# A change to a kernel

A Trainium2 kernel in raw Bass. Each change is traced through the code before it is run; then its result is given, and at the end why.

## The inputs

From the reference program:

~~~python
D_MODEL = 1024
BATCH = 1
SEQ = 2048
DEPTH = 1
SSM_HEADS = 16
SSM_HEAD_DIM = 64
SSM_INNER = SSM_HEADS * SSM_HEAD_DIM
SSM_GROUPS = 4
SSM_HEADS_PER_GROUP = SSM_HEADS // SSM_GROUPS
SSM_STATE = 128
SSM_CONV = 4
SSM_CHUNK = 128
SSM_CONV_DIM = SSM_INNER + 2 * SSM_GROUPS * SSM_STATE
ATTN_HEAD_DIM = 64
ATTN_SLOTS = 8
ATTN_PATTERNS = ((128, 1), (512, 4), (2048, 16))
ATTN_GROUPS = len(ATTN_PATTERNS)
ATTN_Q_WIDTH = ATTN_GROUPS * ATTN_SLOTS * ATTN_HEAD_DIM
ATTN_KV_WIDTH = ATTN_SLOTS * ATTN_HEAD_DIM
ATTN_BLOCK = 128
SC_WIDTH = 512
SC_CONV = 3
N_BRANCH = 3
NORM_EPS = 1e-6
SPLITS = (
    SSM_INNER,
    SSM_CONV_DIM,
    SSM_HEADS,
    ATTN_Q_WIDTH,
    ATTN_KV_WIDTH,
    ATTN_KV_WIDTH,
    ATTN_KV_WIDTH,
    SC_WIDTH,
    SC_WIDTH,
    SC_WIDTH,
    SC_WIDTH,
    N_BRANCH * D_MODEL,
)
IN_WIDTH = sum(SPLITS)
SPLIT_OFFSETS = tuple(int(o) for o in np.cumsum(SPLITS)[:-1])
kernel_name = "hybrid_ssd_dilated_attn_shortconv"
def setup_inputs(seed: int = 0) -> dict:
    key = jax.random.key(seed)
    ks = jax.random.split(key, 16)
    def nrm(k, shape, scale):
        return jax.random.normal(k, shape, jnp.float32) * scale
    x = nrm(ks[0], (BATCH, SEQ, D_MODEL), 1.0)
    norm_pre = 1.0 + nrm(ks[1], (DEPTH, D_MODEL), 0.05)
    norm_post = 1.0 + nrm(ks[2], (DEPTH, D_MODEL), 0.05)
    w_in = nrm(ks[3], (DEPTH, D_MODEL, IN_WIDTH), D_MODEL ** -0.5)
    ssm_conv_w = nrm(ks[4], (DEPTH, SSM_CONV, SSM_CONV_DIM), SSM_CONV ** -0.5)
    ssm_conv_b = nrm(ks[5], (DEPTH, SSM_CONV_DIM), 0.01)
    dt0 = jnp.exp(jax.random.uniform(ks[6], (DEPTH, SSM_HEADS), jnp.float32,
                                     math.log(1e-3), math.log(1e-1)))
    dt_bias = dt0 + jnp.log(-jnp.expm1(-dt0))
    a_log = jnp.log(jax.random.uniform(ks[7], (DEPTH, SSM_HEADS), jnp.float32, 1.0, 16.0))
    d_skip = 1.0 + nrm(ks[8], (DEPTH, SSM_HEADS), 0.05)
    ssm_norm = 1.0 + nrm(ks[9], (DEPTH, SSM_INNER), 0.05)
    sc_conv_w = nrm(ks[10], (DEPTH, SC_CONV, SC_WIDTH), SC_CONV ** -0.5)
    p_ssm = nrm(ks[11], (DEPTH, SSM_INNER, D_MODEL), SSM_INNER ** -0.5)
    p_attn = nrm(ks[12], (DEPTH, ATTN_KV_WIDTH, D_MODEL), ATTN_KV_WIDTH ** -0.5)
    p_sc = nrm(ks[13], (DEPTH, SC_WIDTH, D_MODEL), SC_WIDTH ** -0.5)
    w_out = nrm(ks[14], (DEPTH, D_MODEL, D_MODEL), D_MODEL ** -0.5)
    return {"x": x, "norm_pre": norm_pre, "norm_post": norm_post, "w_in": w_in,
            "ssm_conv_w": ssm_conv_w, "ssm_conv_b": ssm_conv_b, "dt_bias": dt_bias,
            "a_log": a_log, "d_skip": d_skip, "ssm_norm": ssm_norm, "sc_conv_w": sc_conv_w,
            "p_ssm": p_ssm, "p_attn": p_attn, "p_sc": p_sc, "w_out": w_out}
def setup_inputs(seed=0):
    import zlib
    import numpy as np
    out = dict(_drawn_inputs(seed))
    spreads = {}
    factors = {'ssm_conv_b': 6.037, 'd_skip': 9.164}
    for name, (base, spread) in spreads.items():
        noise = np.random.default_rng([zlib.crc32(name.encode()), seed]).standard_normal(out[name].shape)
        drawn = base * np.exp(spread * noise) if base else spread * noise
        out[name] = __import__('jax').numpy.asarray(drawn.astype(out[name].dtype))
    for name, factor in factors.items():
        out[name] = (out[name] * factor).astype(out[name].dtype)
    return out
~~~

## The kernel

This version passes the check below. Parts that the changes do not touch are left out, as marked.

~~~python
from contextlib import ExitStack
import concourse.bass as bass
from concourse import mybir
F32 = mybir.dt.float32
F32R = mybir.dt.float32r
ALU = mybir.AluOpType
ACT = mybir.ActivationFunctionType
P = 128
SEQ, DM = 2048, 1024
KC = DM // P
TILES = SEQ // P
BANK = 512
SPANS = SEQ // BANK
HEADS, HDIM, GROUPS, STATE = 16, 64, 4, 128
SSM = HEADS * HDIM
# ... lines 16 to 18 left out
KV = SLOTS * HDIM
PAIR = 2 * HDIM
OUT_W = HDIM + 1
# ... lines 22 to 25 left out
C_XBC = C_Z + SSM
C_DT = C_XBC + SSM + 2 * GROUPS * STATE
# ... lines 28 to 33 left out
class Scope:
    def __init__(self, nc, stack):
        self.nc, self.stack = nc, stack
        self.cleared = []
    def sb(self, name, shape, dt=F32):
        return self.stack.enter_context(self.nc.sbuf_tensor(name, shape, dt))
    def ps(self, name, shape, dt=F32):
        return self.stack.enter_context(self.nc.psum_tensor(name, shape, dt))
    def sem(self, name):
        return self.stack.enter_context(self.nc.semaphore(name))
    def cleared_sem(self, name):
        self.cleared.append(self.nc.alloc_semaphore(name=name))
        return self.cleared[-1]
    def clear(self):
        self.nc.clear_and_free_semaphores(self.cleared)
# ... lines 49 to 51 left out
def wait_alone(eng, sem, value, carrier):
    eng.wait_ge(sem, value)
    eng.sem_inc(carrier, 1)
def projection_stage(nc, w, d, h, wt, v, ident, eps):
    pairs = {"z": SSM // P // 2, "xbc": (C_DT - C_XBC) // P // 2, "q0": KV // P // 2, "q1": KV // P // 2,
# ... lines 57 to 62 left out
    with ExitStack() as stack:
        s = Scope(nc, stack)
        cleared, cleared_sems = s.cleared_sem, lambda name, n: [s.cleared_sem(f"{name}{i}") for i in range(n)]
# ... lines 66 to 77 left out
        squared = raw[:, 1].rearrange("p c n -> p (c n)")
        dt_raw = work[:HEADS, 0]
        t0, t1, t2, t3 = (work[:, 1, j * TILES * HEADS:(j + 1) * TILES * HEADS] for j in range(4))
        ps_dt, ps_cs, ps_last = (acc[:, 1, at:at + TILES * HEADS] for at in (2 * BANK, 3 * BANK, 3 * BANK + TILES * HEADS))
        x_loaded, pre_loaded = cleared_sems("n_x_loaded", 4), cleared("n_pre_loaded")
        summed, std_made, rstd_made, hi_made, id_zero, id_ready, eps_ready = (
            cleared("n_" + n) for n in ("summed", "std_r", "rstd_r", "hi_r", "id_zero", "id_ready", "eps_ready"))
        scaled = cleared("n_scaled")
        h_made = cleared("n_h_made")
        tr_made = cleared("n_tr_made")
        lo_made = cleared("n_lo_made")
        raw_loaded = cleared_sems("p_raw_loaded", 2)
        consts_loaded = cleared("p_consts_loaded")
        hi_ready = cleared("p_hi_ready")
        carried_v = cleared("p_carried_v")
        carried = cleared("p_carried")
# ... lines 94 to 97 left out
        conv_step = cleared("p_conv_step")
        q_hi_made = cleared("p_q_hi_r")
        hi_stored, lo_stored = cleared_sems("p_hi_stored", 2), cleared_sems("p_lo_stored", 2)
# ... lines 101 to 107 stand in the diff
        def tile_of(n, part, half):
            return h[half][:, bass.ds(n - TILES // 2 * half, 1), part].rearrange("p o c t -> p (o c) t")
        with nc.Block() as block:
            @block.sync
            def _(sp):
                def load(slot, use, col):
                    sp.wait_ge(w_made[slot], use + 1)
                    sp.dma_start(raw[:, slot], w["w_in"][0, :, bass.ds(col, P)].rearrange("(c p) n -> p c n", p=P)
# ... lines 116 to 119 left out
                sp.dma_start(w_pre[:], w["norm_pre"][0:1, :].to_broadcast([P, DM])).then_inc(pre_loaded, 16)
# ... lines 121 to 124 left out
                with sp.Fori(0, TILES // 4 - 1) as i:
                    for k in range(4):
                        n = 4 * i + 4 + k
                        sp.wait_ge(scaled, n + 1)
                        sp.dma_start(x_sb[:, k], w["x"][0, bass.ds(n * P, P), :]).then_inc(x_loaded[k], 16)
                sp.wait_ge(summed, TILES)
# ... lines 131 to 149 left out
                with sp.Fori(0, SC // P) as f:
# ... lines 151 to 154 left out
                gates_done = pairs["gates"] // 3
                run("gates", C_MERGE, 0, gates_done)
                sp.wait_ge(sc_done, SC // P + 1)
                sp.dma_start(dt_raw, d["dt"][0:HEADS, :]).then_inc(dt_loaded, 16)
                for to, of in ((bias_b, "dt_bias"), (alog_b, "a_log"), (v["dskip"], "d_skip")):
                    sp.dma_start(to[:], w[of][0:1, :].to_broadcast([P, HEADS])).then_inc(dt_loaded, 16)
                run("gates", C_MERGE, gates_done)
                load(1, n_pairs, C_MERGE)
                load(0, n_pairs + 1, C_MERGE + P)
# ... lines 164 to 169 stand in the diff
            def _(pool):
                for k in range(2):
                    pool.sem_inc(w_made[k], 1)
                pool.sem_inc(h_made, 2)
                pool.memset(eps[:], EPS).then_inc(eps_ready, 1)
                pool.memset(ident[:], 0.0).then_inc(id_zero, 1)
                pool.wait_ge(id_zero, 1)
                pool.affine_select(out=ident[:], in_=ident[:], compare_op=ALU.not_equal, fill=1.0, base=0,
# ... lines 178 to 182 left out
                def split(slot, use, n):
                    pool.wait_ge(raw_loaded[slot], 16 * use + 16)
                    wait_alone(pool, acc_made[slot], use + 1, carried)
# ... lines 186 to 200 left out
                pool.tensor_copy(w_hi[:, 2], raw[:, 1]).then_inc(first_made, 1)
                pool.wait_ge(first_made, 1)
                pool.tensor_tensor(w_lo[:, 2], raw[:, 1], w_hi[:, 2], ALU.subtract)
            @block.tensor
            def _(pe):
# ... lines 206 to 223 left out
                def product(slot, use, spans=SPANS):
                    pe.wait_ge(w_made[slot], use + 2)
                    pe.wait_ge(acc_taken[slot], use + 1)
                    for t in range(spans):
                        last = span_of(slot, t)
                    last.then_inc(acc_made[slot], 1)
# ... lines 230 to 233 left out
                for t in range(SPANS):
                    for q in range(4):
                        if 4 * t + 4 + q < TILES:
# ... lines 237 to 240 left out
                last.then_inc(acc_made[0], 1)
                with pe.Fori(0, base["gates"]) as i:
                    product(1, i)
# ... lines 244 to 250 stand in the diff
                        pe.wait_ge(dt_loaded, 64)
                        pe.wait_ge(turn, 2)
                        for c in range(TILES):
                            last = pe.transpose(ps_dt[:, c * HEADS:(c + 1) * HEADS], dt_raw[:, c * P:(c + 1) * P],
                                                ident[:HEADS, :HEADS])
                        last.then_inc(turn, 1)
                    if third == 1:
# ... lines 258 to 261 left out
            def _(act):
# ... lines 263 to 269 left out
                def root(n, k):
                    at = slice(k, k + 1)
                    act.wait_ge(summed, n + 1)
                    act.activation(std[:, at], ssum[:, at], ACT.Sqrt, bias=eps[:], scale=1.0 / DM).then_inc(std_made, 1)
                def scale(n, k):
                    at = slice(k, k + 1)
                    act.wait_ge(rstd_made, n + 1)
                    act.wait_ge(h_made, n + 1)
                    act.activation(x_scaled[:, k % 2], x_sb[:, k], ACT.Identity, scale=rstd[:, at]).then_inc(scaled, 1)
# ... lines 279 to 365 left out
                for third in range(3):
# ... lines 367 to 372 left out
                    if third == 0:
                        act.wait_ge(turn, 5)
                        act.activation(t1, t1, ACT.Exp, scale=-1.0).then_inc(turn, 1)
                        act.wait_ge(turn, 7)
                        act.activation(t3, t2, ACT.Ln).then_inc(turn, 1)
                        act.activation(alog_b[:], alog_b[:], ACT.Exp).then_inc(turn, 1)
                    if third == 1:
                        act.wait_ge(turn, 17)
                        act.activation(v["ecs"][:], ps_cs, ACT.Exp).then_inc(turn, 1)
                        act.activation(v["elast"][:], ps_last, ACT.Exp).then_inc(turn, 1)
                        act.wait_ge(turn, 20)
                        act.activation(t1, t0, ACT.Exp).then_inc(turn2, 1)
# ... lines 385 to 387 left out
            def _(dve):
# ... lines 389 to 396 left out
                def invert(n, k):
                    at = slice(k, k + 1)
                    dve.wait_ge(std_made, n + 1)
                    dve.reciprocal(rstd[:, at], std[:, at]).then_inc(rstd_made, 1)
# ... lines 401 to 422 left out
                with dve.Fori(0, pairs["xbc"]) as i:
                    for k in range(2):
# ... lines 425 to 428 left out
                        dve.tensor_scalar(work[:, k], acc[:, slot], cw[:, bass.ds(b, 1), 3].rearrange("p o -> p o"),
                                          cb[:, bass.ds(b, 1)], ALU.mult, ALU.add).then_inc(conv_step, 1)
# ... lines 431 to 437 left out
                for g, (_, r) in enumerate(PATTERNS):
                    with dve.Fori(0, pairs["q0"]) as i:
                        for k in range(2):
                            slot, use, n = 1 - k, base[f"q{g}"] + i + k, 2 * g + i
                            if g == 0:
                                dve.wait_ge(conv_taken, 2 * 2 * pairs["xbc"] // 2 + 2)
# ... lines 444 to 467 left out
                tt, ts, stt = dve.tensor_tensor, dve.tensor_scalar, dve.scalar_tensor_tensor
# ... lines 469 to 471 left out
                tt(chunked(t0), chunked(ps_dt), every(bias_b[:]), ALU.add).then_inc(turn, 1)
# ... lines 473 to 475 left out
                ts(t2, t1, 1.0, None, ALU.add).then_inc(turn, 1)
                dve.wait_ge(turn, 9)
                ts(t2, t2, -1.0, None, ALU.add).then_inc(turn, 1)
                dve.wait_ge(turn, 10)
                ts(v["dt"][:], t2, 0.0, None, ALU.is_equal).then_inc(turn, 1)
                dve.wait_ge(turn, 11)
                tt(t3, t3, v["dt"][:], ALU.add)
                tt(t2, t2, v["dt"][:], ALU.add).then_inc(turn, 1)
                dve.wait_ge(turn, 12)
                dve.reciprocal(t2, t2)
                tt(t3, t3, t1, ALU.mult).then_inc(turn, 1)
                dve.wait_ge(turn, 13)
                tt(t3, t3, t2, ALU.mult).then_inc(turn, 1)
# ... lines 489 to 492 left out
                dve.wait_ge(turn, 19)
                dve.tensor_copy(v["cs"][:], ps_cs).then_inc(turn2, 1)
                dve.wait_ge(turn2, 1)
# ... lines 496 to 501 stand in the diff
    raw, w_hi, w_lo = wt["raw"], wt["w_hi"], wt["w_lo"]
    dt, cs, ecs, elast, wdec, tri, dskip = (v[n] for n in ("dt", "cs", "ecs", "elast", "wdec", "tri", "dskip"))
    with ExitStack() as stack:
        s = Scope(nc, stack)
        xbc_t = wt["work"][:].rearrange("p k (b t) -> p k b t", t=P)
        z_t = s.sb("s_zt", [P, 2, KC, P])
        x_tok, xdec, xd, sdec, state, yg, y, sq, yn = (
# ... lines 509 to 526 stand in the diff
        x_transposed, b_transposed, cb_ready, z_transposed = (
# ... lines 528 to 535 stand in the diff
        y_made = s.sem("s_y_made")
        decay_made = s.sem("s_decay_made")
        fall_made = s.sem("s_fall_made")
# ... lines 539 to 550 left out
        def spread(ap, n, width=HDIM):
            return ap.unsqueeze(2).to_broadcast([P, n, width])
        with nc.Block() as block:
            @block.sync
            def _(sp):
                def load_chunk(c, k, first=False):
                    at = bass.ds(c * P, P)
# ... lines 558 to 563 stand in the diff
                        "(c p) n -> p c n", p=P)).then_inc(raw_loaded, 16)
                def store_item(i, j):
                    sp.wait_ge(item_taken, ITEMS * i + j + 2)
                    sp.dma_start(d["gates"][bass.ds(3 * i + j // 2, 1), :, HALF + j % 2 * BANK:HALF + (j % 2 + 1) * BANK
                                            ].rearrange("o p t -> p (o t)"), g_out[:, j % 2]
                                 ).then_inc(g_stored[j % 2], 16)
                def chunks(i, last):
                    for k in range(2):
                        c = 2 * i + k
                        if not (last and k):
                            sp.wait_ge(y_made, 4 * c + 8)
                            load_chunk(c + 1, 1 - k)
# ... lines 576 to 587 stand in the diff
                    chunks(i, False)
                chunks(PAIRS - 1, True)
                sp.wait_ge(stored, 16 * TILES + 16)
                for j in range(2):
# ... lines 592 to 600 stand in the diff
                    pool.tensor_copy(w_hi[:, slot], raw[:, 0]).then_inc(w_hi_made, 1)
                    pool.wait_ge(w_hi_made, u)
                    pool.tensor_tensor(w_lo[:, slot], raw[:, 0], w_hi[:, slot], ALU.subtract).then_inc(w_made, 1)
                def chunks(i, last):
                    for k in range(2):
                        c = 2 * i + k
                        at = bass.ds(c * HEADS, HEADS)
# ... lines 608 to 615 stand in the diff
                        wait_alone(pool, update_made, c + 1, carried)
                        pool.tensor_tensor(heads(xdec[:]), heads(x_tok[:]), spread(wdec[:, at], HEADS), ALU.mult
                                           ).then_inc(xdec_ready, 1)
                        pool.wait_ge(gated, c + 1)
                        pool.tensor_tensor(heads(xd[:]), heads(x_tok[:]), spread(dskip[:], HEADS), ALU.mult
# ... lines 621 to 623 left out
                        elif not last:
                            split(3 * i + 3, 2)
                            split(3 * i + 4, 0)
# ... lines 627 to 633 stand in the diff
            @block.tensor
            def _(pe):
                pe.sem_inc(y_made, 8)
# ... lines 637 to 640 left out
                with pe.Fori(0, PAIRS) as i:
                    for k in range(2):
                        c = 2 * i + k
                        b_t, c_t = xbc_t[:, k, 8:12], xbc_t[:, k, 12:16]
                        def gates(half):
                            j, part = 3 * k + half // 2, half % 2
                            slot, first = (j // 2 + 2) % 3, 4 * (j % 2)
# ... lines 648 to 651 left out
                            for b in range(4 * part, 4 * part + 4):
                                hi, lo = (h[:, first:first + 4, q, b] for q in range(2))
                                pe.matmul(acc_tiled, w_hi[:, slot, b], hi, start=b == 0, stop=False)
                                pe.matmul(acc_tiled, w_hi[:, slot, b], lo, start=False, stop=False)
# ... lines 656 to 668 stand in the diff
                            for j in range(4):
                                at = slice(j * HDIM, (j + 2) * HDIM)
                                pe.matmul(flat_y[:, g % 2, at], mix[:, g % 2, j], xdt[:, g * GW + j * HDIM:
                                          g * GW + (j + 2) * HDIM], start=True, stop=True)
                            pe.matmul(ps_y[:, g % 2, 1], c_t[:, g], state[:, g * GW:(g + 1) * GW], start=True,
                                      stop=True).then_inc(y_made, 1)
                        pe.wait_ge(loaded[k], 16 * i + 16)
                        pe.wait_ge(gated, c + 1)
                        for b in range(KC):
                            last = pe.transpose(ps_x[:, b * P:(b + 1) * P], xbc_t[:, k, b], ident[:])
                        last.then_inc(x_transposed, 1)
                        pe.wait_ge(out_taken, c + 1)
# ... lines 681 to 688 stand in the diff
                        last.then_inc(cb_ready, 1)
                        gates(0)
                        pe.wait_ge(z_loaded[k], 16 * i + 16)
                        pe.wait_ge(x_tok_ready, c + 1)
# ... lines 693 to 706 stand in the diff
                        gates(3)
                        pe.wait_ge(b_tok_ready, c + 1)
                        pe.wait_ge(xdec_ready, c + 1)
# ... lines 710 to 714 left out
                        gates(4)
                        gates(5)
                        pe.wait_ge(yn_made, c + 1)
                        pe.wait_ge(state_made, c + 2)
                        for b in range(KC):
                            last = pe.transpose(ps_m[:, b * P:(b + 1) * P], yn[:, b * P:(b + 1) * P], ident[:])
                        last.then_inc(out_made, 1)
# ... lines 722 to 728 stand in the diff
                act.sem_inc(loaded[0], 16)
                act.activation(w_hi[:, 0], raw[:, 0], ACT.Copy).then_inc(w_hi_made, 1)
                for j in range(2):
                    act.sem_inc(g_stored[j], 16)
                with act.Fori(0, PAIRS) as i:
                    for k in range(2):
                        c = 2 * i + k
                        def take_item(j):
                            act.wait_ge(item_made, ITEMS * i + j + 5)
# ... lines 738 to 751 stand in the diff
                        act.wait_ge(b_transposed, c + 1)
                        act.wait_ge(update_made, c + 1)
                        act.activation(b_tok[:], ps_m[:, :BANK], ACT.Copy).then_inc(b_tok_ready, 1)
# ... lines 755 to 764 left out
                        last.then_inc(squared, 1)
                        act.wait_ge(squared, c + 1)
                        act.activation(std[:], ss[:], ACT.Sqrt, bias=eps[:], scale=1.0 / GW).then_inc(std_made, 1)
                        take_item(3 * k + 2)
                        act.wait_ge(out_made, c + 1)
# ... lines 770 to 773 left out
            def _(dve):
# ... lines 775 to 781 left out
                tt, stt = dve.tensor_tensor, dve.scalar_tensor_tensor
                with dve.Fori(0, PAIRS) as i:
                    for k in range(2):
                        c = 2 * i + k
                        dve.wait_ge(cb_ready, c + 1)
                        tt(cbm[:], ps_m[:, BANK:].rearrange("p (g l) -> p g l", l=P),
                           tri[:].unsqueeze(1).to_broadcast([P, GROUPS, P]), ALU.mult).then_inc(cbm_ready, 1)
                        dve.wait_ge(cbm_ready, c + 1)
# ... lines 790 to 796 stand in the diff
                            dve.wait_ge(y_made, 4 * c + g + 9)
                            tt(heads(y[:, at]), heads(ps_y[:, g % 2, 1]), spread(ecs[:, bass.ds(c * HEADS + 4 * g, 4)], 4),
                               ALU.mult).then_inc(yo_ready, 1)
                            dve.wait_ge(yo_ready, 4 * c + g + 1)
                            tt(y[:, at], ps_y[:, g % 2, 0], y[:, at], ALU.add).then_inc(y_taken, 1)
# ... lines 802 to 811 left out
                        tt(y[:], y[:], xd[:], ALU.add).then_inc(skip_added, 1)
                        dve.wait_ge(skip_added, c + 1)
                        dve.wait_ge(z_transposed, c + 1)
                        tt(yg[:], ps_x[:], y[:], ALU.mult).then_inc(gated, 1)
                        dve.wait_ge(sdec_ready, c + 1)
                        dve.wait_ge(update_made, c + 2)
                        tt(state[:], ps_m[:], sdec[:], ALU.add).then_inc(state_made, 1)
                        dve.wait_ge(std_made, c + 1)
                        dve.reciprocal(rstd[:], std[:]).then_inc(rstd_made, 1)
                        dve.wait_ge(rstd_made, c + 1)
# ... lines 822 to 824 left out
                        last.then_inc(yn_made, 1)
# ... lines 826 to 828 left out
    for p, at, n in (("p_ssm", 0, 8), ("p_sc", 8, 4)):
        sp.dma_start(raw[:, at:at + n], w[p][0, :, :P].rearrange("(c p) n -> p c n", p=P)).then_inc(loaded, 16)
def attention_stage(nc, w, d, ident, raw, y_lo):
# ... lines 832 to 839 left out
    with ExitStack() as stack:
# ... lines 841 to 867 left out
        carried = s.sem("a_carried")
# ... lines 869 to 900 left out
        with nc.Block() as block:
# ... lines 902 to 966 left out
            def _(pe):
# ... lines 968 to 971 left out
                with pe.Fori(0, PAIRS) as i:
# ... lines 973 to 1006 left out
                    def output(j):
# ... lines 1008 to 1013 left out
                        for e in range(2):
                            first = 2 - width(g, b + e) // P
# ... lines 1016 to 1028 left out
            def _(act):
# ... lines 1030 to 1033 left out
                with act.Fori(0, PAIRS) as i:
                    evacuate_v(act, 1, copy, i)
                    for j in range(NS + 2):
                        if j < NS:
# ... lines 1038 to 1040 left out
                            for e in range(2):
                                n = width(g, b + e)
                                last = act.activation(probs[:, j % 4, e, 2 * P - n:], scores[:, j % 4, e, 2 * P - n:],
                                                      ACT.Exp, bias=att[:, g, b + e, 2 * OUT_W + sl:2 * OUT_W + sl + 1],
                                                      scale=-1.0)
# ... lines 1046 to 1052 left out
            def _(dve):
# ... lines 1054 to 1060 left out
                with dve.Fori(0, PAIRS) as i:
                    evacuate_v(dve, 0, dve.tensor_copy, i)
                    for j in range(NS + 5):
                        if j < NS:
# ... lines 1065 to 1068 left out
                            wait_alone(dve, s_made, NS * i + j + 1 + NS, carried)
# ... lines 1070 to 1084 left out
BRANCHES = [("y_ssm", "p_ssm", 0, 8), ("y_sc", "p_sc", 8, 4), ("y_attn", "p_attn", 12, 4)]
def merge_branches_stage(nc, w, d, ident, raw, y_lo_of_ssd):
    NM, UNITS, LATE, FULL, SECOND = DM // P, 20, 4, 8, 12
    with ExitStack() as stack:
# ... lines 1089 to 1100 left out
        ps = s.ps("b_ps", [P, KV // P, 2 * P])
# ... lines 1102 to 1135 left out
        with nc.Block() as block:
            @block.sync
            def _(sp):
                def load_weights(first, u):
                    sp.wait_ge(w_made, LATE if first == LATE else u)
# ... lines 1141 to 1216 left out
            def _(pool):
                pool.sem_inc(ya_made, 1)
                tt = pool.tensor_tensor
# ... lines 1220 to 1247 left out
            def _(act):
# ... lines 1249 to 1252 left out
                def load_y(br, half):
                    y, _, first, n = BRANCHES[br]
                    for c in range(n):
                        act.dma_start(y_raw[first + c], d[y][c, :, half * HALF:(half + 1) * HALF]
                                      ).then_inc(y_loaded[(first + c) // 4], 16)
                def hi_of_y(br, half, part=None):
                    _, _, first, n = BRANCHES[br]
# ... lines 1260 to 1276 left out
                def weights_of_windows(pair):
                    act.wait_ge(low_made, pair + 1)
                    act.activation(ex[:], low[:], ACT.Exp, scale=-1.0).then_inc(ex_made, 1)
                def gates(u, use):
# ... lines 1281 to 1315 left out
            def _(pe):
                pe.sem_inc(turned, 1)
                def products(u, k, first):
                    pe.wait_ge(w_made, u + 1)
                    for lane, br in lanes(first, k):
                        _, _, at, n = BRANCHES[br]
                        pe.wait_ge(acc_taken[lane], use_of(lane, u, first) + 1)
                        steps = [(c, t) for c in range(at, at + n) for t in range(2)]
                        for c, t in sorted(steps, key=lambda x: x[1]) if first == LATE else steps:
                            if first == LATE and c == at:
                                pe.wait_ge(ya_made, 2 * t + 3)
                            if first in (0, SECOND) and t == 0:
                                pe.wait_ge(y1_made if first else y0_made, c + 1)
# ... lines 1329 to 1348 left out
            def _(dve):
# ... lines 1350 to 1353 left out
                tt = dve.tensor_tensor
                def weigh(pair):
                    of = lambda g, at: att[:, :, g, :, 2 * OUT_W + at:2 * OUT_W + at + 2]
                    sums = lambda t: att[:, t, :, :, :2 * OUT_W].rearrange("p g a (s q) -> p g a s q", q=OUT_W)[:, :, :, :, HDIM]
# ... lines 1358 to 1360 left out
                    tt(slots(top[:]), of(0, 0), of(1, 0), ALU.min).then_inc(step, 1)
                    dve.wait_ge(step, 5 * pair + 1)
                    tt(slots(top[:]), slots(top[:]), of(2, 0), ALU.min).then_inc(step, 1)
# ... lines 1364 to 1378 left out
                    tt(ex[:], ex[:], den[:].unsqueeze(2).to_broadcast([P, 2, 3, SLOTS]), ALU.mult).then_inc(ex_scaled, 1)
# ... lines 1380 to 1386 left out
                    tt(window(0), window(0), window(1), ALU.add).then_inc(o1_half, 1)
                    dve.wait_ge(o1_half, pair + 1)
                    tt(whole(1), window(0), window(2), ALU.add).then_inc(o1_made, 1)
                def gate_attention(pair):
                    dve.wait_ge(turned, pair + 2)
                    dve.wait_ge(g_loaded, 16 * (pair + 1))
                    tt(g_t[:], ps[:], g_t[:], ALU.mult).then_inc(gated, 1)
# ... lines 1394 to 1396 left out
                def gate_lane(lane, n):
                    dve.wait_ge(acc_made[lane], n + 1)
                    dve.wait_ge(gate_made[lane], n + 1)
                    tt(gate[:, lane], acc[:, lane], gate[:, lane], ALU.mult).then_inc(acc_taken[lane], 1)
                def add_first(n, k, use):
# ... lines 1402 to 1404 left out
                    tt(total[:, k], gate[:, 0], gate[:, 1], ALU.add).then_inc(summed, 1)
                def add_attention(k, lane, n):
                    dve.wait_ge(acc_taken[lane], n + 2)
                    tt(total[:, k], total[:, k], gate[:, lane], ALU.add).then_inc(summed, 1)
                def lo_of_y(chunks, base, made):
                    for c in chunks:
                        dve.wait_ge(y_hi_made, base + c + 1)
                        tt(y_lo[c], y_raw[c], y_hi[:, c].bitcast(F32), ALU.subtract).then_inc(made, 1)
# ... lines 1413 to 1447 left out
def use_of(lane, u, first=None):
    first = first if first is not None else u if isinstance(u, int) else 12
    return u if first < 4 else 4 + (u - 4) // 2 if first < 8 else u - 8 if lane == 2 else u - 2
def output_stage(nc, w, d, out, eps):
    with ExitStack() as stack:
# ... lines 1453 to 1466 left out
        m_hi_made, squared, std_made, rstd_made = (s.sem("o_" + n) for n in ("mhi_r", "sq_r", "std_r", "rstd_r"))
# ... lines 1468 to 1470 left out
        y_made = s.sem("o_y_made")
        y_free = s.sem("o_y_free")
        stored = s.sems("o_stored", 2)
        with nc.Block() as block:
            @block.sync
            def _(sp):
# ... lines 1477 to 1480 left out
                def load_x(c, k):
                    sp.wait_ge(y_made, c + 1)
                    sp.dma_start(x_sb[:, k], w["x"][0, bass.ds(c * P, P), :]).then_inc(x_loaded[k], 16)
# ... lines 1484 to 1486 left out
                sp.dma_start(w_post[:], w["norm_post"][0:1, :].to_broadcast([P, DM])).then_inc(post_loaded, 16)
# ... lines 1488 to 1495 left out
            def _(act):
# ... lines 1497 to 1500 left out
                def finish(c, k):
                    act.wait_ge(acc_made, c + 3)
                    act.activation(sq[:, k], acc[:, k], ACT.Square, accum_out=ss[:, k:k + 1]).then_inc(squared, 1)
                    act.wait_ge(squared, c + 1)
                    act.activation(std[:, k:k + 1], ss[:, k:k + 1], ACT.Sqrt, bias=eps[:], scale=1.0 / DM
                                   ).then_inc(std_made, 1)
# ... lines 1507 to 1518 left out
            def _(pool):
                pool.sem_inc(y_free, 2)
                with pool.Fori(0, TILES // 2) as i:
                    for k in range(2):
                        c = 2 * i + k
                        pool.wait_ge(y_made, c + 3)
                        pool.dma_start(out[0, bass.ds(c * P, P), :], y[:, k]).then_inc(stored[k], 16)
# ... lines 1526 to 1528 left out
            def _(pe):
                pe.sem_inc(acc_made, 2)
                def product(c, k):
                    pe.wait_ge(m_made, c + 3)
                    pe.wait_ge(acc_taken, c + 1)
                    for b in range(KC):
                        pe.wait_ge(w_made, b + 1)
                        for t in range(2):
                            span = slice(t * BANK, (t + 1) * BANK)
                            to = acc[:, k, span]
                            pe.matmul(to, m_hi[:, k, b], w_hi[:, b, span], start=b == 0, stop=False)
                            pe.matmul(to, m_hi[:, k, b], w_lo[:, b, span], start=False, stop=False)
                            last = pe.matmul(to, m_lo[:, k, b], w_hi[:, b, span], start=False, stop=b == KC - 1)
                    last.then_inc(acc_made, 1)
# ... lines 1543 to 1546 left out
            def _(dve):
                dve.sem_inc(m_made, 2)
                dve.sem_inc(acc_taken, 2)
                dve.sem_inc(y_made, 2)
# ... lines 1551 to 1553 left out
                def finish(c, k, use):
                    dve.wait_ge(std_made, c + 1)
                    dve.reciprocal(rstd[:, k:k + 1], std[:, k:k + 1]).then_inc(rstd_made, 1)
                    dve.wait_ge(rstd_made, c + 1)
# ... lines 1558 to 1562 left out
                    dve.tensor_tensor(y[:, k], y[:, k], x_sb[:, k], ALU.add).then_inc(y_made, 1)
# ... lines 1564 to 1568 left out
                with dve.Fori(0, TILES // 2 - 1) as i:
# ... lines 1570 to 1572 left out
                lo(TILES - 1, 1)
                finish(TILES - 2, 0, TILES // 2 - 1)
                finish(TILES - 1, 1, TILES // 2 - 1)
def build(nc, w, out):
    def scratch(name, shape):
# ... lines 1578 to 1583 stand in the diff
         "att": scratch("s_att", [3, SEQ, SLOTS // 2, PAIR + 4]),
         "y_attn": scratch("s_yattn", [4, P, SEQ]), "merged": scratch("s_merged", [8, P, SEQ])}
    with ExitStack() as stack:
        s = Scope(nc, stack)
        ident = s.sb("ident", [P, P])
        eps = s.sb("eps", [P, 1])
        with ExitStack() as inner:
            k = Scope(nc, inner)
            h1 = k.sb("h1", [P, TILES // 2, 2, KC, P], F32R)
            wt = {"raw": k.sb("raw", [P, 2, KC, P]), "w_hi": k.sb("w_hi", [P, 3, KC, P], F32R),
                  "w_lo": k.sb("w_lo", [P, 3, KC, P], F32R), "work": k.sb("work", [P, 2, SEQ])}
            v = {n: k.sb("v_" + n, [P, TILES * HEADS]) for n in ("dt", "a", "cs", "ecs", "elast", "wdec")}
            v.update({"tri": k.sb("v_tri", [P, P]),
                      "ones": k.sb("v_ones", [P, P]), "dskip": k.sb("v_dskip", [P, HEADS])})
            with nc.sbuf_tensor("h0", [P, TILES // 2, 2, KC, P], F32R) as h0:
                projection_stage(nc, w, d, (h0, h1), wt, v, ident, eps)
# ... lines 1600 to 1620 left out
~~~

## The check

Each version is built for the chip and then run in the instruction-level simulator with its race detector on. The run must end, and the outputs must be finite and agree with the reference within bounds. A version can fail by a data race, a semaphore race, a deadlock, NaN or inf, wrong values, a read of memory that it has not written, or a refusal by the build. The simulator fills memory that was never written with NaN and refuses most reads of bytes that still belong to an earlier tile.

## Change 1, to the kernel above

~~~diff
--- before.py
+++ after.py
@@ -101,7 +101,8 @@
         conv_taken = cleared("p_conv_taken")
         sc_step = cleared("p_sc_step")
         sc_done = cleared("p_sc_done")
-        dt_loaded, turn, turn2, first_made = (cleared("p_" + n) for n in ("dt_loaded", "turn", "turn2", "first_made"))
+        dt_loaded, turn, turn2, first_made, cs_turned, cs_taken, cs_stored = (
+            cleared("p_" + n) for n in ("dt_loaded", "turn", "turn2", "first_made", "cs_turned", "cs_taken", "cs_stored"))
         chunk_loaded = cleared("p_chunk_loaded")
         def tiled(ap):
             return ap.rearrange("p (n t) -> p n t", t=P)
@@ -164,6 +165,10 @@
                 sp.wait_ge(turn, 3)
                 sp.dma_start(work[:, 0].rearrange("p (b t) -> p b t", t=P), d["xbc"][:, :, :P].rearrange("b p t -> p b t")
                              ).then_inc(chunk_loaded, 16)
+                sp.wait_ge(cs_taken, 1)
+                sp.dma_start(d["cs"].rearrange("(a c) h l -> (c h) a l", a=2), t2.rearrange("p (a l) -> p a l", a=2)
+                             ).then_inc(cs_stored, 16)
+                sp.wait_ge(cs_stored, 16)
                 sp.wait_ge(chunk_loaded, 16)
                 sp.wait_ge(raw_loaded[0], 16 * (n_pairs + 2))
             @block.gpsimd
@@ -244,7 +249,16 @@
                     product(0, i + 1)
                 for third in range(3):
                     at = base["gates"] + third * pairs["gates"] // 3
-                    with pe.Fori(0, pairs["gates"] // 3) as i:
+                    first = 2 if third == 2 else 0
+                    if third == 2:
+                        with pe.Fori(0, first) as i:
+                            product(1, at + i, spans=SPANS // 2)
+                            product(0, at + i + 1, spans=SPANS // 2)
+                        pe.wait_ge(turn2, 1)
+                        for a in range(2):
+                            last = pe.transpose(ps_dt[:, a * P:(a + 1) * P], v["cs"][:, a * P:(a + 1) * P], ident[:])
+                        last.then_inc(cs_turned, 1)
+                    with pe.Fori(first, pairs["gates"] // 3) as i:
                         product(1, at + i, spans=SPANS // 2)
                         product(0, at + i + 1, spans=SPANS // 2)
                     if third == 0:
@@ -496,6 +510,8 @@
                 tt(t0, ps_last, v["cs"][:], ALU.subtract).then_inc(turn, 1)
                 dve.wait_ge(turn2, 2)
                 tt(v["wdec"][:], v["dt"][:], t1, ALU.mult).then_inc(turn, 1)
+                dve.wait_ge(cs_turned, 1)
+                dve.tensor_copy(t2, ps_dt).then_inc(cs_taken, 1)
         s.clear()
 def ssd_gates_stage(nc, w, d, h, wt, v, ident, eps):
     PAIRS, UNITS, ITEMS = TILES // 2, 3 * DM // P, 6
@@ -509,18 +525,16 @@
             s.sb("s_" + n, [P, SSM]) for n in ("xtok", "xdec", "xd", "sdec", "state", "yg", "y", "sq", "yn"))
         norm_b = s.sb("s_norm", [P, SSM])
         b_tok = s.sb("s_btok", [P, GROUPS * STATE])
-        cs_now = s.sb("s_csnow", [P, 2, HEADS])
+        sums = s.sb("s_sums", [P, HEADS, P])
         xdt = s.sb("s_xdt", [P, SSM + HDIM])
         cbm = s.sb("s_cbm", [P, GROUPS, P])
         fall = s.sb("s_fall", [P, 2, 4, P])
-        decay = s.sb("s_decay", [P, 2, 4, P])
         mix = s.sb("s_mix", [P, 2, 4, P])
         ss, std, rstd = (s.sb(n, [P, GROUPS]) for n in ("s_ss", "s_std", "s_rstd"))
         y_out = s.sb("s_yout", [P, KC, P])
         g_out = s.sb("s_gout", [P, 2, BANK])
         ps_x = s.ps("s_psx", [P, SSM])
         ps_m = s.ps("s_psm", [P, SSM])
-        ps_bc = s.ps("s_psbc", [P, BANK])
         ps_y = s.ps("s_psy", [P, 2, 2, GW])
         acc = s.ps("s_acc", [P, BANK])
         loaded, z_loaded, norm_loaded = s.sems("s_loaded", 2), s.sems("s_z_loaded", 2), s.sem("s_norm_loaded")
@@ -528,8 +542,8 @@
             s.sem(n) for n in ("s_xT", "s_bT", "s_cb", "s_zT"))
         x_tok_ready, b_tok_ready, cbm_ready, yo_ready, skip_added, sdec_ready = (
             s.sem(n) for n in ("s_xtok_r", "s_btok_r", "s_cbm_r", "s_yo_r", "s_skip_r", "s_sdec_r"))
-        cs_ready, xdt_ready, xdec_ready, squared, bc_ready, std_made, rstd_made, yn_made, out_made = (
-            s.sem(n) for n in ("s_cs_r", "s_xdt_r", "s_xdec_r", "s_sq_r", "s_bc_r", "s_std_r", "s_rstd_r", "s_yn_r",
+        sums_loaded, xdt_ready, xdec_ready, squared, std_made, rstd_made, yn_made, out_made = (
+            s.sem(n) for n in ("s_sums_loaded", "s_xdt_r", "s_xdec_r", "s_sq_r", "s_std_r", "s_rstd_r", "s_yn_r",
                                "s_out_r"))
         stored, carried = s.sem("s_stored"), s.sem("s_carried")
         raw_loaded, w_hi_made, g_stored = s.sem("s_raw_loaded"), s.sem("s_whi_r"), s.sems("s_g_stored", 2)
@@ -558,6 +572,9 @@
                     if not first:
                         sp.dma_start(xbc_t[:, k], d["xbc"][:, :, at].rearrange("b p t -> p b t")).then_inc(loaded[k], 16)
                     sp.dma_start(z_t[:, k], d["z"][:, :, at].rearrange("b p t -> p b t")).then_inc(z_loaded[k], 16)
+                def load_sums(c):
+                    sp.dma_start(sums[:].rearrange("p h l -> p (h l)"), d["cs"][bass.ds(c, 1)].rearrange(
+                        "o h l -> o (h l)").to_broadcast([P, HEADS * P])).then_inc(sums_loaded, 16)
                 def load_unit(u):
                     sp.wait_ge(w_made, u)
                     sp.dma_start(raw[:, 0], w["w_in"][0, :, bass.ds(C_MERGE + P * u, P)].rearrange(
@@ -576,12 +593,16 @@
                             load_unit(3 * i + 2 + k)
                         store_item(i, 3 * k)
                         store_item(i, 3 * k + 1)
+                        if not (last and k):
+                            sp.wait_ge(fall_made, 4 * c + 4)
+                            load_sums(c + 1)
                         if k and not last:
                             load_unit(3 * i + 4)
                         store_item(i, 3 * k + 2)
                         sp.wait_ge(out_taken, c + 2)
                         sp.dma_start(d["y_ssm"][:, :, bass.ds(c * P, P)].rearrange("b p t -> p b t"), y_out[:]
                                      ).then_inc(stored, 16)
+                load_sums(0)
                 load_chunk(0, 0, first=True)
                 sp.dma_start(norm_b[:], w["ssm_norm"][0:1, :].to_broadcast([P, SSM])).then_inc(norm_loaded, 16)
                 with sp.Fori(0, PAIRS - 1) as i:
@@ -592,9 +613,6 @@
                     sp.wait_ge(g_stored[j], 16 * UNITS + 16)
             @block.gpsimd
             def _(pool):
-                def take_cs(c, k):
-                    wait_alone(pool, y_made, 4 * c + 4, carried)
-                    pool.tensor_copy(cs_now[:, k], cs[:, bass.ds(c * HEADS, HEADS)]).then_inc(cs_ready, 1)
                 def split(u, slot):
                     pool.wait_ge(raw_loaded, 16 * u - 16)
                     wait_alone(pool, item_made, 2 * u, carried)
@@ -608,8 +626,6 @@
                         wait_alone(pool, x_tok_ready, c + 1, carried)
                         pool.tensor_tensor(heads(xdt[:, :SSM]), heads(x_tok[:]), spread(dt[:, at], HEADS), ALU.mult
                                            ).then_inc(xdt_ready, 1)
-                        if not (last and k):
-                            take_cs(c + 1, 1 - k)
                         wait_alone(pool, state_made, c + 1, carried)
                         pool.tensor_tensor(heads(sdec[:]), heads(state[:]), spread(elast[:, at], HEADS), ALU.mult
                                            ).then_inc(sdec_ready, 1)
@@ -627,7 +643,6 @@
                 pool.sem_inc(xd_made, 1)
                 pool.memset(xdt[:, SSM:], 0.0)
                 pool.memset(state[:], 0.0).then_inc(state_made, 1)
-                pool.tensor_copy(cs_now[:, 0], cs[:, :HEADS]).then_inc(cs_ready, 1)
                 with pool.Fori(0, PAIRS - 1) as i:
                     chunks(i, False)
                 chunks(PAIRS - 1, True)
@@ -656,13 +671,6 @@
                                 last = pe.matmul(acc_tiled, w_lo[:, slot, b], hi, start=False, stop=b == KC - 1)
                             if part == 1:
                                 last.then_inc(item_made, 1)
-                        def running_sums(g):
-                            pe.wait_ge(fall_made, 4 * c + g + 2)
-                            for j in range(4):
-                                at = 4 * g + j
-                                last = pe.transpose(ps_bc[:, j * P:(j + 1) * P],
-                                                    cs_now[:, k, at:at + 1].to_broadcast([P, P]), ident[:])
-                            last.then_inc(bc_ready, 1)
                         def group(g):
                             pe.wait_ge(mix_made, 4 * c + g + 3)
                             pe.wait_ge(y_taken, 4 * c + g + 1)
@@ -681,8 +689,6 @@
                         for g in range(GROUPS):
                             last = pe.transpose(ps_m[:, g * P:(g + 1) * P], b_t[:, g], ident[:])
                         last.then_inc(b_transposed, 1)
-                        pe.wait_ge(cs_ready, c + 1)
-                        running_sums(0)
                         for g in range(GROUPS):
                             last = pe.matmul(ps_m[:, BANK + g * P:BANK + (g + 1) * P], b_t[:, g], c_t[:, g],
                                              start=True, stop=True)
@@ -693,14 +699,11 @@
                         for b in range(KC):
                             last = pe.transpose(ps_x[:, b * P:(b + 1) * P], z_t[:, k, b], ident[:])
                         last.then_inc(z_transposed, 1)
-                        running_sums(1)
                         pe.wait_ge(xdt_ready, c + 1)
                         pe.wait_ge(state_made, c + 1)
                         group(0)
                         gates(1)
-                        running_sums(2)
                         group(1)
-                        running_sums(3)
                         gates(2)
                         group(2)
                         group(3)
@@ -722,7 +725,6 @@
             @block.scalar
             def _(act):
                 act.sem_inc(decay_made, 2)
-                act.sem_inc(fall_made, 2)
                 act.sem_inc(out_taken, 1)
                 act.sem_inc(stored, 16)
                 act.sem_inc(item_taken, 1)
@@ -738,14 +740,15 @@
                             act.wait_ge(g_stored[j % 2], 48 * i + 16 * (j // 2) + 16)
                             act.activation(g_out[:, j % 2], acc[:], ACT.Copy).then_inc(item_taken, 1)
                         def decays(g):
-                            act.wait_ge(bc_ready, 4 * c + g + 1)
+                            if g == 0:
+                                act.wait_ge(sums_loaded, 16 * c + 16)
                             act.wait_ge(mix_made, 4 * c + g + 1)
                             for j in range(4):
-                                last = act.activation(fall[:, g % 2, j], ps_bc[:, j * P:(j + 1) * P], ACT.Relu,
+                                last = act.activation(fall[:, g % 2, j], sums[:, 4 * g + j], ACT.Relu,
                                                       bias=cs[:, bass.ds(c * HEADS + 4 * g + j, 1)], scale=-1.0)
                             last.then_inc(fall_made, 1)
-                            act.wait_ge(fall_made, 4 * c + g + 3)
-                            act.activation(decay[:, g % 2], fall[:, g % 2], ACT.Exp, scale=-1.0).then_inc(decay_made, 1)
+                            act.wait_ge(fall_made, 4 * c + g + 1)
+                            act.activation(fall[:, g % 2], fall[:, g % 2], ACT.Exp, scale=-1.0).then_inc(decay_made, 1)
                         act.wait_ge(x_transposed, c + 1)
                         act.wait_ge(xd_made, c + 1)
                         act.activation(x_tok[:], ps_x[:], ACT.Copy).then_inc(x_tok_ready, 1)
@@ -790,7 +793,7 @@
                         def combine(g):
                             dve.wait_ge(decay_made, 4 * c + g + 3)
                             dve.wait_ge(y_made, 4 * c + g + 7)
-                            tt(mix[:, g % 2], decay[:, g % 2], cbm[:, g].unsqueeze(1).to_broadcast([P, 4, P]),
+                            tt(mix[:, g % 2], fall[:, g % 2], cbm[:, g].unsqueeze(1).to_broadcast([P, 4, P]),
                                ALU.mult).then_inc(mix_made, 1)
                         def take(g):
                             at = slice(g * GW, (g + 1) * GW)
@@ -1578,6 +1581,7 @@
         return nc.dram_tensor(name, shape, F32, kind="Internal").ap()
     d = {"dt": scratch("s_dt", [P, SEQ]), "z": scratch("s_z", [SSM // P, P, SEQ]),
          "xbc": scratch("s_xbc", [16, P, SEQ]), "qs": scratch("s_qs", [12, 2, P, SEQ]),
+         "cs": scratch("s_cs", [TILES, HEADS, P]),
          "kv": scratch("s_kv", [8, P, SEQ]),
          "g": scratch("s_g", [4, P, SEQ]), "y_sc": scratch("s_ysc", [4, P, SEQ]),
          "gates": scratch("s_gates", [24, P, SEQ]), "y_ssm": scratch("s_yssm", [8, P, SEQ]),
~~~

### Trace

1. The diff, hunk by hunk.
- Projection: cleared semaphores `cs_turned`, `cs_taken`, `cs_stored`.
- Sync: waits `cs_taken`, stores `t2` to `d["cs"]`, waits `cs_stored`.
- Tensor: third 2 split at trip 2; two transposes of `v["cs"]` into `ps_dt`.
- Vector: copies `ps_dt` to `t2`.
- SSD stage: `sums` [P,16,128] replaces `cs_now`, `decay`, `ps_bc`; `sums_loaded` replaces `cs_ready`, `bc_ready`.
- Sync: `load_sums`, issued once per chunk behind `fall_made`.
- Pool: `take_cs` and the first `cs_now` copy removed.
- Tensor: `running_sums` removed, with its waits on `fall_made` and `cs_ready`.
- Scalar: head start of 2 on `fall_made` removed; Relu reads `sums`; Exp in place in `fall`.
- Vector: `combine` reads `fall`.
- Build: scratch `cs` [16,16,128].

2. Does the split loop keep every product? `pairs["gates"]` is 24 tiles / 2 = 12, a third is 4. Thirds 0 and 1 run `Fori(0, 4)`. Third 2 runs i = 0, 1, then the transposes, then `Fori(2, 4)` with i = 2, 3. Uses `at + i` are four in a row, as before.

3. Which bank do the transposes hit? `ps_dt` is `acc[:, 1, 1024:1280]`, the third bank of slot 1. Products with `spans=SPANS // 2` write the first two banks of a slot. `ps_cs` and `ps_last` start at 3*BANK, the fourth. The columns 0:128 and 128:256 fit the 256 wide view. The Trainium skill's PSUM page has `first_mm` clear bits over a bank, not data, so the second transpose leaves the first one's result alone.

4. Are operands ready? `pe.wait_ge(turn2, 1)`: the first increment is the copy into `v["cs"]`. Scalar's increment of `turn2` waits for `turn` 20, and the subtraction giving 20 follows `dve.wait_ge(turn2, 1)`. So value 1 has a single source. The old Vector read of `ps_dt` (`tt(chunked(t0), chunked(ps_dt), ...)`) lies many `turn` values before that copy, so the overwrite is ordered.

5. Can that wait block? Vector needs `turn` 19, from Tensor's end of third 1 and Scalar's `ecs` and `elast`. Scalar does those after draining third 1. Neither needs third 2. The second of Tensor's two early trips needs `acc_taken`, which Scalar gives once it passes `turn` 20, itself given by Vector without Tensor. Vector then waits `cs_turned`, Tensor's next act. No cycle.

6. Is `t2` free? It is `work[:, 1, 512:768]`. Scalar's Ln read precedes `turn` 8; Vector's last printed read is `tt(t3, t3, t2, ALU.mult)`, then `turn` 14. Lines 489 to 492 are left out, but any access there is before 19. The chunk load writes `work[:, 0]` only. `gates` staging is in left-out lines; the wdec read of `t1` in the same area already runs unordered against third 2's evacuation. That does not settle `t2`, though no printed line writes 512:768 in third 2.

7. Layout. Column of `cs` is 16c + h. Half a of the transpose holds columns 128a..128a+127, so partition 16c' + h is chunk 8a + c'. The store maps `(a c) h l -> (c h) a l` with a=2: c' 0..7, h 0..15, partition 16c' + h. For a=1, partition 35: chunk 8+2=10, head 3, column 163 = 10*16+3. Correct. Strides 2048 and 128 of c and h merge with a single step 128. The shapes are [128,2,128] on both sides.

8. Is the DRAM write finished before `load_sums(0)`? `sp.wait_ge(cs_stored, 16)` stands before the block's end; the DMA page says the full 16 means all data landed. That also frees `t2` before the next stage loads into `work[:, 1]`, and leaves the semaphore idle before `s.clear()`. `cs_turned` and `cs_taken` are each waited by their consumer too.

9. `load_sums`: source [1, 2048] broadcast to 128 partitions, as the norm load does. Chunks: 0 before the loops; c+1 at each c from 0 to 13 in the Fori; in the last pair k=0 gives c=14, loading 15; k=1 none. All 16 loaded once.

10. Count of `fall_made`, now from 0. Chunk c, group g: after the fourth Relu it is 4c+g+1, exactly what the Exp waits for. Sync waits 4c+4 before load c+1: at c=0, 4; c=7, 32; c=14, 60, all four groups' Relus of that chunk. No other engine increments it. Scalar waits `sums_loaded` at 16c+16 in group 0; load c+1 is issued only after Scalar passed that, so one DMA is in flight per semaphore. Groups 1 to 3 follow on the same engine.

11. In-place `fall`: who guards reuse? `combine(g)` makes `mix_made` 4c+g+3, as `group(g)` waits for that, so its base is 2. Relu of group g+2 waits `mix_made` 4c+g+3, thus after Vector's read of the same slot. Group 0 of chunk 1 waits 5: combine(2) of chunk 0 gives 0+2+3 = 5. Right. Vector reads after `decay_made` 4c+g+3 with base 2, incremented by the Exp.

12. Does Sync's new wait deadlock? Relu 3 of chunk c waits `mix_made` 4c+4, combine(1), which needs `y_made` 4c+8, the prior chunk's groups. What Sync holds back is `load_unit(3i+4)`, `store_item(i, 3k+2)` and the `y_ssm` store. Unit 3i+4 serves the next pair. `take_item(3k+2)` stands after the std step, which depends on `gated`, hence on all four groups. `decays` placement is in left-out lines, yet this data dependence puts group 3 earlier. No circle.

13. Removed waits. Did `take_cs`'s `y_made` wait guard Pool's writes? `xdt` waits `x_tok_ready`, behind transposes that come after the previous chunk's groups on Tensor, where matmuls complete in program order. `sdec` waits `state_made`, `xdec` waits `update_made`, `xd` waits `gated`. Did `fall_made` on Tensor guard anything but `ps_bc`? `ps_x` has `gated` and `x_tok_ready`; `ps_y` and `mix` have `y_taken` and `mix_made`; the full `ps_m` update comes after `group(0)`, whose `mix_made` implies `cbm_ready`, and after `b_tok_ready`. Nothing is left bare.

14. Values: the old `ps_bc[:, l]` was cs of position l on every partition; `sums[:, 4g+j, l]` is the same number. Relu(cs_s - cs_l) then exp of its negative is unchanged.

15. Space. Outer and inner tensors: 516 + 65536 (`h1`) + 8192 + 24576 + 16384 + 6144 + 1088 = 122436. Stage: 8192 + 36864 + 4096 + 2048 + 8192 + 4352 + 2048 + 8192 + 48 + 8192 = 82224. Total 204660 against about 212,800 usable; growth is 3968. PSUM shrinks by a bank.

16. Forecast: no fault found. The riskiest access is the reload of `sums` under Scalar's Relus, closed by `sp.wait_ge(fall_made, 4 * c + 4)`; next the in-place `fall`, closed by `mix_made`. The residual doubt is the unseen staging of the gates. A pass is expected.

Verdict before the run: it passes the check (chance of passing: 88 in 100).

### Result

The version passed the check. It also gave the right result on a Trainium2 chip.

## Why change 1 passed

A near version failed with a data race:

~~~text
RaceCondition: Single-core race (core 0)
WRITE(s_sums) without proper synchronization with prior op WRITE(s_sums) that updates s_sums_loaded to 16, but this WRITE only waited on s_sums_loaded >= 0 since its last clear or decrement (18 increments before that are not counted). Both are SDMA packets (numbered per (queue, engine) ring, over the whole run, in the order their producers registered them): prior is packets on HWDGE queue of SP (qSPDynamicHW) engines 0,1,2,3,4,5,6,7,8,9,10,11,12,13,14,15 (#122 on engine 0); current is packets on HWDGE queue of SP (qSPDynamicHW) engines 0,1,2,3,4,5,6,7,8,9,10,11,12,13,14,15 (#126 on engine 0):  [cut]
[cut]
~~~

From that version to this one:

~~~diff
--- before.py
+++ after.py
@@ -572,7 +572,8 @@
                     if not first:
                         sp.dma_start(xbc_t[:, k], d["xbc"][:, :, at].rearrange("b p t -> p b t")).then_inc(loaded[k], 16)
+                    sp.dma_start(z_t[:, k], d["z"][:, :, at].rearrange("b p t -> p b t")).then_inc(z_loaded[k], 16)
+                def load_sums(c):
                     sp.dma_start(sums[:].rearrange("p h l -> p (h l)"), d["cs"][bass.ds(c, 1)].rearrange(
                         "o h l -> o (h l)").to_broadcast([P, HEADS * P])).then_inc(sums_loaded, 16)
-                    sp.dma_start(z_t[:, k], d["z"][:, :, at].rearrange("b p t -> p b t")).then_inc(z_loaded[k], 16)
                 def load_unit(u):
                     sp.wait_ge(w_made, u)
@@ -593,4 +594,7 @@
                         store_item(i, 3 * k)
                         store_item(i, 3 * k + 1)
+                        if not (last and k):
+                            sp.wait_ge(fall_made, 4 * c + 4)
+                            load_sums(c + 1)
                         if k and not last:
                             load_unit(3 * i + 4)
@@ -599,4 +603,5 @@
                         sp.dma_start(d["y_ssm"][:, :, bass.ds(c * P, P)].rearrange("b p t -> p b t"), y_out[:]
                                      ).then_inc(stored, 16)
+                load_sums(0)
                 load_chunk(0, 0, first=True)
                 sp.dma_start(norm_b[:], w["ssm_norm"][0:1, :].to_broadcast([P, SSM])).then_inc(norm_loaded, 16)
~~~

The easiest place to break is the single buffer `sums`, rewritten for every chunk while Scalar reads it. Here Sync issues `load_sums(c + 1)` only after `sp.wait_ge(fall_made, 4 * c + 4)`. `fall_made` starts at 0 and rises once per group, after the fourth Relu, so 4c+4 means all four groups of chunk c have read `sums`. Group 0 first passed `act.wait_ge(sums_loaded, 16 * c + 16)`, so the previous load had fully landed too. One wait therefore orders the new write behind both the readers and the earlier write.

The near version issued the same DMA inside `load_chunk`, behind only `sp.wait_ge(y_made, 4 * c + 8)`. At c=0 the value 8 is met by `pe.sem_inc(y_made, 8)` alone. The load for chunk 1 could start while the load for chunk 0 was in flight. The message says this: the prior WRITE(s_sums) updates `s_sums_loaded` to 16, and the second WRITE waited only on >= 0.

Both packets use the same SP queue and engines. The DMA skill page says that this does not order them and that the full completion count does.

The trace in hindsight. The forecast was right. Step 10 decided it: 4, 32 and 60 at c=0, 7 and 14 recount correctly, and so does "one DMA is in flight per semaphore". Step 9's sixteen loads, step 11's value 5 and step 15's 204660 bytes also hold. Step 6 rested on left-out lines: "already runs unordered against third 2's evacuation" is a guess, since the staging of the gates is not printed. Steps 5 and 12 leaned on unprinted `acc_taken` increments and on the unprinted placement of `decays`. The pass settles these doubts for the simulator: no race was reported on `t2` and no deadlock arose. On the chip, the run gave the right result.

To carry over. When a single buffer is reloaded by DMA inside a loop, check that the wait before each reload counts the last reader of the current contents and is not already met by a head start; that reader's own wait on the full load count then orders the two writes as well.
